# A change to a kernel

A Trainium2 kernel in raw Bass. Each change is traced through the code before it is run; then its result is given, and at the end why.

## The inputs

From the reference program:

~~~python
D_MODEL = 1024
BATCH = 1
SEQ = 256
DEPTH = 2
CTX_LEN = 256
GRID_W = 64
HEAD_DIM = 64
SSM_WIDTH = 512
SSM_GROUP = 16
SSM_GROUPS = SSM_WIDTH // SSM_GROUP
SSM_STATE = 64
DT_MIN = 0.001
DT_MAX = 0.1
GQA_HEADS = 8
GQA_KV_HEADS = 2
GQA_WIDTH = GQA_HEADS * HEAD_DIM
GQA_KV_WIDTH = GQA_KV_HEADS * HEAD_DIM
NA_HEADS = 8
NA_WIDTH = NA_HEADS * HEAD_DIM
NA_WIN_H = 8
NA_WIN_W = 16
Q_BLOCK = 128
ROPE_BASE = 10000.0
N_BRANCH = 3
IN_WIDTHS = (SSM_WIDTH, GQA_WIDTH, GQA_KV_WIDTH, GQA_KV_WIDTH, NA_WIDTH, NA_WIDTH, NA_WIDTH, N_BRANCH * D_MODEL)
IN_WIDTH = sum(IN_WIDTHS)
N_EXPERTS = 16
N_EXPERT_GROUPS = 4
EXPERTS_PER_GROUP = N_EXPERTS // N_EXPERT_GROUPS
TOP_K = 2
EXPERT_FF = 512
NORM_EPS = 1e-6
kernel_name = "hybrid_s5_gqa_natten_moe_dit"
~~~

The reference program's inputs, by name, type and shape:

~~~text
x: float32 [1, 256, 1024]
c: float32 [1, 1024]
ctx: float32 [1, 256, 1024]
c_ctx: float32 [1024]
w_mod: float32 [2, 1024, 6144]
b_mod: float32 [2, 6144]
norm1_g: float32 [2, 1024]
norm2_g: float32 [2, 1024]
w_in: float32 [2, 1024, 5888]
ssm_lam_re: float32 [2, 2, 32, 64]
ssm_lam_im: float32 [2, 2, 32, 64]
ssm_log_dt: float32 [2, 2, 32]
ssm_b_re: float32 [2, 2, 32, 64, 16]
ssm_b_im: float32 [2, 2, 32, 64, 16]
ssm_c_re: float32 [2, 2, 32, 16, 64]
ssm_c_im: float32 [2, 2, 32, 16, 64]
ssm_d: float32 [2, 512]
ssm_w_glu: float32 [2, 512, 512]
gqa_q_norm_g: float32 [2, 64]
gqa_k_norm_g: float32 [2, 64]
na_rpb: float32 [2, 8, 15, 31]
w_branch: float32 [2, 3, 512, 1024]
w_out: float32 [2, 1024, 1024]
router_w: float32 [1024, 16]
router_b: float32 [16]
moe_w_gate: float32 [2, 16, 1024, 512]
moe_w_up: float32 [2, 16, 1024, 512]
moe_w_down: float32 [2, 16, 512, 1024]
final_norm_g: float32 [1024]
~~~

## The kernel

This version passes the check below. Parts that the changes do not touch are left out, as marked.

~~~python
import math
from contextlib import ExitStack
import numpy as np
import concourse.bass as bass
from concourse import mybir
F32 = mybir.dt.float32
ALU = mybir.AluOpType
ACT = mybir.ActivationFunctionType
AX = mybir.AxisListType
P = 128
D = 1024
KD = D // P
CTX, LAT = 256, 256
NTOK = CTX + LAT
LAYERS = 2
GRID_W = 64
GRID_H = LAT // GRID_W
HD = 64
HEADS = 8
WID = 512
KW = WID // P
WIN_W = 16
RPB_ROWS, RPB_COLS = 15, 31
RPB_PAD = 2 * GRID_W - 1
NGRP, GRP, NST = 32, 16, 64
STEP = P // GRP
NCH = NTOK // STEP
NCC = CTX // STEP
GQ = 4
NQ = NGRP // GQ
NPOS = STEP + 2
NB = NCH // STEP
NEXP, EGRP = 16, 4
EXP_GROUPS = NEXP // EGRP
KF = 4
EPS = 1e-6
FAR = 1e30
ROUND = 12582912.0
SLOT = 2048
RING = 6
NMOD = 12
MOD1 = 4
BS = 64
MAXBLK = 32
SHELVES = 3
def shelf(e):
    if e == NEXP - 1:
        return 1, NEXP // SHELVES
    return e % SHELVES, e // SHELVES
ON_RING = sum(shelf(e)[0] == 0 for e in range(NEXP))
def columns(*sizes):
    at, out = 0, {}
    for name, n in sizes:
        out[name] = slice(at, at + n)
        at += n
    return out, at
MISC, N_MISC = columns(("bmod", 48), ("n1", KD), ("n2", KD), ("qg", 1), ("kg", 1))
SSM, N_SSM = columns(("lre", NGRP), ("lim", NGRP), ("ldt", NGRP), ("bre", NGRP * GRP), ("bim", NGRP * GRP),
                     ("cre", NGRP * GRP), ("cim", NGRP * GRP))
CON, N_CON = columns(("ident", P), ("head_mean", P), ("model_mean", P), ("rot", P), ("cos", LAT), ("sin", LAT),
# ... lines 61 to 66 left out
PI_BELOW = 3.1415925
R_FIRST, R_SECOND, R_PICK, R_NONE = 20, 21, 22, 23
R_ROW, R_PART = 1, 4
BANKS = 4
def attention_pairs(layer):
    return [(br, i, q0, CTX if q0 < CTX else NTOK)
            for br in range(2) for i in range(KW) for q0 in range(0 if layer == 0 else CTX, NTOK, P)]
LAG = 3
AHEAD = 2
BRANCHES = (1, 2, 0)
IN_ROUND = {5: 0, 6: 1, 7: 2}
IN_STEP = {1: 3}
def mod_jobs(l, blocks):
    return [(l, kind, n) for n in blocks for kind in ("mr", "mc")]
def projections(l):
    return ([(l, "qa", m) for m in range(KW)] + [(l, "ka"), (l, "va")] + [(l, "kn", m) for m in range(2)] +
            [(l, "vn", m) for m in range(KW)] + [(l, "kn", m) for m in range(2, KW)] +
            [(l, "qn", m) for m in range(KW)])
IN_LOOP = 1 + NQ + 1 + AHEAD
def in_loop(fill, q):
    return fill[IN_LOOP:IN_LOOP + 2] if q == 0 else fill[IN_LOOP + 1 + q:IN_LOOP + 2 + q]
def mix_order():
    order = [("gate", hf, b, m) for hf in range(2) for b in BRANCHES for m in range(KW)]
    return order[:KW] + [("glu", m) for m in range(KW)] + order[KW:]
# ... lines 91 to 93 left out
    def projected(job):
        _, kind, m = (*job, 0)[:3]
        if kind in ("ka", "va"):
            return [(job, [("kv", 0)])]
        return [(job, [("vn", 0), ("vn", 1)] if kind == "vn" else [(kind, m // 2)])]
# ... lines 99 to 125 left out
    at = {name: i for i, name in enumerate(dict.fromkeys(n for _, names in steps for n in names))}
# ... lines 127 to 170 left out
JOB = tile_jobs()
AT, RELEASE = zip(*(slot_tables(l) for l in range(LAYERS)))
N_STATIC = [len(at) for at in AT]
FIRST = [sum(N_STATIC[k] + NEXP * RING for k in range(l)) for l in range(LAYERS)]
USED = [sum(N_STATIC[:l]) for l in range(LAYERS)]
class Link:
    def __init__(self, eng, sem):
        self.eng, self.sem, self.n = eng, sem, 0
    def __call__(self, ins, more=0):
        self.n += 1
        ins.then_inc(self.sem, 1)
        self.eng.wait_ge(self.sem, self.n + more)
def spread(ap, axis, n):
    v = ap.unsqueeze(axis)
    shape = list(v.shape)
    shape[axis] = n
    return v.broadcast_to(shape)
def backbone(nc, xT, wpack, misc, ssm, dskip, rpb, const, outT):
    ctx = ExitStack()
    with ctx:
        def sb(name, shape):
            return ctx.enter_context(nc.sbuf_tensor(name, shape, F32))
        def sem(name):
            return ctx.enter_context(nc.semaphore(name))
        def sems(name, n):
            return [sem(f"{name}{i}") for i in range(n)]
        u_dram = nc.dram_tensor("u_scratch", [STEP, KW, P, NCH], F32, kind="Internal").ap()
        y_dram = nc.dram_tensor("y_scratch", [STEP, KW, P, NCH], F32, kind="Internal").ap()
        sorted_in = nc.dram_tensor("sorted_in", [MAXBLK * BS, D], F32, kind="Internal").ap()
        sorted_out = nc.dram_tensor("sorted_out", [MAXBLK * BS, D], F32, kind="Internal").ap()
# ... lines 201 to 203 left out
        con = sb("con", [P, N_CON])
# ... lines 205 to 222 left out
        tab = ctx.enter_context(nc.sbuf_tensor("tab", [P, NEXP + 1], mybir.dt.int32))
        rows = ctx.enter_context(nc.sbuf_tensor("rows", [P, 2, NTOK // P], mybir.dt.int32))
        ARENA = 18944
        arena = sb("arena", [P, ARENA])
        def cut(start, shape, parts=P):
            n = int(np.prod(shape))
            assert start + n <= ARENA, (start, shape)
            v = arena[0:parts, start:start + n]
            if len(shape) > 1:
                names = "abcd"[:len(shape)]
                v = v.rearrange(f"p ({' '.join(names)}) -> p {' '.join(names)}", **dict(zip(names, shape)))
            return v, start + n
# ... lines 235 to 255 left out
        zs, _ = cut(SSM["bre"].start, [GQ, (2 * STEP - 1) * GRP], parts=GRP)
# ... lines 257 to 265 left out
        mg, _ = cut(a3, [KD, NTOK])
# ... lines 267 to 270 left out
        hot, hot_too = (rt.rearrange("p k t e -> p (k t e)")[:, k * 64:(k + 4) * 64]
                        .rearrange("p (t s) -> p t s", s=BS) for k in (8, 12))
        hrow, a7 = cut(a7, [D], parts=BS)
        hsT, a7 = cut(a7, [KD, BS])
        hid, a7 = cut(a7, [WID], parts=BS)
        hidT, a7 = cut(a7, [KF, BS])
        ysb, a7 = cut(a7, [WID])
        third = ARENA - 6 * SLOT
        ht, a7 = cut(a7, [NTOK // P, D])
        assert a7 <= third + SLOT
        flat = lambda v: v[:].rearrange("p k n -> p (k n)")
# ... lines 282 to 286 left out
        N_EARLY = [0, 2]
        N_READY = [3, RING]
        pair_rows = [[twin[t][:, j * D:(j + 1) * D] for t in range(NTOK // P)] for j in range(2)]
        tile_ps = ctx.enter_context(nc.psum_tensor("tile_ps", [P, BANKS, 512], F32))
        turn_ps = ctx.enter_context(nc.psum_tensor("turn_ps", [P, 2, 512], F32))
        out_ps = ctx.enter_context(nc.psum_tensor("out_ps", [P, 2, 512], F32))
        gu_bank = [tile_ps[:, 0, 0:256], turn_ps[:, 0, 0:256]]
        hid_bank = [tile_ps[:, 2, 0:2 * BS], turn_ps[:, 1, 0:2 * BS]]
        rows_bank, y_bank = tile_ps[:, 1, :], tile_ps[:, 3, :]
        const_in = sem("const_in")
        slot_in = sems("slot_in", RING)
        slot_used = sem("slot_used")
        tile_full, tile_free = sems("tile_full", BANKS), sems("tile_free", BANKS)
        turn_full, turn_free = sems("turn_full", 2), sems("turn_free", 2)
        out_full, out_free = sems("out_full", 2), sems("out_free", 2)
        dve_link, act_link, pool_link = sem("dve_link"), sem("act_link"), sem("pool_link")
        csil_zero, csil_done, mod_done = sem("csil_zero"), sem("csil_done"), sem("mod_done")
        sq_done, hx_done, h_done, h_odd = sem("sq_done"), sem("hx_done"), sem("h_done"), sem("h_odd")
        ssm_in = sem("ssm_in")
        u_out, ug_in, y_out, y_in = sem("u_out"), sem("ug_in"), sem("y_out"), sem("y_in")
        wm_done, carried = sem("wm_done"), sem("carried")
        trig_in, trig_out = sem("trig_in"), sem("trig_out")
        pow_done, cp_done, zd_done, tm_in = sem("pow_done"), sem("cp_done"), sem("zd_done"), sem("tm_in")
        qsq_done, qnorm_done, rope_done = sem("qsq_done"), sem("qnorm_done"), sem("rope_done")
        bias_in = sem("bias_in")
        max_done, inv_done, prob_done = sem("max_done"), sem("inv_done"), sem("prob_done")
        gelu_done, glu_done, mix_done = sem("gelu_done"), sem("glu_done"), sem("mix_done")
        re_done, chosen, route_done = sem("re_done"), sem("chosen"), sem("route_done")
        twin_in, rest_in = sems("twin_in", RING), sems("rest_in", RING)
        spread_out, filled, hot_done = sem("spread_out"), sem("filled"), sem("hot_done")
        per_block = lambda name: [sem(f"{name}_{l}") for l in range(LAYERS)]
        hrow_in, turned_in, hsT_done = per_block("hrow_in"), per_block("turned_in"), per_block("hsT_done")
        gu_full, sg_done, hid_done = per_block("gu_full"), per_block("sg_done"), per_block("hid_done")
        turned_hid, hidT_done = per_block("turned_hid"), per_block("hidT_done")
        down_full, y_taken, rows_out = per_block("down_full"), per_block("y_taken"), per_block("rows_out")
        rows_in = sems("rows_in", NTOK // P)
        half_sum, pair_sum, turned_sum, moe_done = (
            sem("half_sum"), sem("pair_sum"), sem("turned_sum"), sem("moe_done"))
        fin_done, stored = sem("fin_done"), sem("stored")
        def c(name):
            return con[:, CON[name]]
        def s_(name):
            return sm[:, SSM[name]]
        def bank(job):
            return tile_ps[:, JOB[job] % BANKS, :]
        def wait_full(eng, job, beyond=0):
            n = JOB[job]
            eng.wait_ge(tile_full[n % BANKS], n // BANKS + 1 + beyond)
        def wait_taken(eng, job, beyond=0):
            n = JOB[job]
            eng.wait_ge(tile_free[n % BANKS], n // BANKS + 1 + beyond)
        def wait_bank(pe, job, beyond=0):
            n = JOB[job]
            if n >= BANKS:
                pe.wait_ge(tile_free[n % BANKS], n // BANKS + beyond)
        def full(job, ins):
            ins.then_inc(tile_full[JOB[job] % BANKS], 1)
        def free(job, ins):
            ins.then_inc(tile_free[JOB[job] % BANKS], 1)
        def static_loads(l, p):
            return (N_STATIC[l] - 1 - p) // RING + 1
        def loads_before(l, p):
            return sum(static_loads(k, p) + ON_RING for k in range(l))
        def before(eng, e):
            return eng.value_load(tab[0:1, e:e + 1], min_val=min(e, 1) * e, max_val=MAXBLK - 1)
        def shelf_slots(l, e):
            return (ring_slots, twin, rest_of[l])[shelf(e)[0]]
        def shelf_in(l, e, n):
            on, turn = shelf(e)
            if on == 0:
                return slot_in[n], 16 * (loads_before(l, n) + static_loads(l, n) + turn + 1)
            per_layer = sum(shelf(k)[0] == on for k in range(NEXP))
            return (twin_in, rest_in)[on - 1][n], 16 * (l * per_layer + turn + 1)
# ... lines 360 to 367 left out
        def _(sp):
            sp.dma_start(con[:], const_dram).then_inc(const_in, 16)
            sp.dma_start(mis[:], misc.rearrange("l p n -> p l n")).then_inc(const_in, 16)
            sp.dma_start(x[:], xT.rearrange("(k p) n -> p k n", p=P)).then_inc(const_in, 16)
            def load(dst, arrived, n):
                src = wpack[n].rearrange("p (k n) -> p k n", k=dst.shape[1]) if len(dst.shape) == 3 else wpack[n] if isinstance(n, int) else wpack[bass.ds(n, 1)].rearrange("a p n -> (a p) n")
                sp.dma_start(dst, src).then_inc(arrived, 16)
# ... lines 375 to 418 left out
            sp.wait_ge(stored, 16 * KD)
        @block.tensor
        def _(pe):
            def mm(out, lhsT, rhs, start=True, stop=True):
                return nc.tensor.matmul(out, lhsT, rhs, start=start, stop=stop)
            def slot(l, name, parts=KD):
                n = AT[l][name]
                pe.wait_ge(slot_in[n % RING], 16 * (loads_before(l, n % RING) + n // RING + 1))
                return ring[:, n % RING, :].rearrange("p (k n) -> p k n", k=parts)
            def begin_job(job, ins, l=None):
                n = RELEASE[job[0] if l is None else l].get(job, 0)
                if n:
                    ins.then_inc(slot_used, n)
            def product(job, terms, out=None, begin=True, end=True):
                if begin:
                    wait_bank(pe, job)
                out = bank(job) if out is None else out
                for k, (lhsT, rhs) in enumerate(terms):
                    ins = mm(out, lhsT, rhs, k == 0, k == len(terms) - 1)
                    if k == 0 and begin:
                        begin_job(job, ins)
                if end:
                    full(job, ins)
            def mean_square(job, total, nn, c0):
                wait_bank(pe, job)
                for k in range(KD):
                    pe.wait_ge(sq_done, nn * KD + k + 1)
                    g = k % 4
                    ins = mm(bank(job)[32 * g:32 * g + 32, c0:], c("thirty"), h[:, k, c0:], k < 4, k >= 4)
                    if k == 0 and job[0] < LAYERS:
                        begin_job(job, ins)
                full(job, ins)
                wait_bank(pe, total)
                wait_taken(pe, job)
                full(total, mm(bank(total)[:, c0:], c("model_mean"), qsq[:, c0:]))
            def project(job, w, m, src, c0):
                product(job, [(w[:, k, m * P:(m + 1) * P], src[:, k, c0:]) for k in range(w.shape[1])],
                        bank(job)[:, c0:])
            def modulation(l, n, during):
                job = (l, "mr", n)
                wait_bank(pe, job)
                for half in range(2):
                    w = slot(during, ("mod", l, n, half), 4)
                    for k in range(4):
                        ins = mm(bank(job)[32 * k:32 * k + 32, :], csil[:, 4 * half + k, :], w[:, k, :],
                                 half == 0, half == 1)
                        if k == 0:
                            begin_job((*job, half), ins, during)
                full(job, ins)
            def modulation_columns(l, n):
                wait_taken(pe, (l, "mr", n))
                job = (l, "mc", n)
                wait_bank(pe, job)
                for t in range(4):
                    ins = mm(bank(job)[:, 2 * t:2 * t + 2], mrow[:, t * P:(t + 1) * P], c("rows"))
                full(job, ins)
            def projection(job, c0):
# ... lines 476 to 486 left out
                    for n in range(2):
                        w = slot(l, ("vn", n))
                        product(job, [(h[:, k, m * P:(m + 1) * P], w[:, k, :]) for k in range(KD)],
                                bank(job)[:, n * 256:(n + 1) * 256], n == 0, n == 1)
            pe.wait_ge(const_in, 48)
            pe.wait_ge(csil_done, 1)
            for l in range(LAYERS):
                c0 = 0 if l == 0 else CTX
                mean_square((l, "ms1"), (l, "ms1_sum"), 2 * l, 0)
                if l == 0:
                    for n in range(MOD1):
                        modulation(0, n, 0)
                        modulation_columns(0, n)
                for m in range(KW):
                    if m == 0:
                        w = slot(l, ("u", 0))
                        wait_bank(pe, (l, "u", 0))
                        for k in range(KD):
                            pe.wait_ge(h_done, 2 * l * KD + k + 1)
                            if k % 2:
                                pe.wait_ge(h_odd, 2 * l * (KD // 2) + k // 2 + 1)
                            ins = mm(bank((l, "u", 0)), w[:, k, 0:P], h[:, k, :], k == 0, k == KD - 1)
                            if k == 0:
                                begin_job((l, "u", 0), ins)
# ... lines 511 to 515 left out
                for q in range(NQ + 1):
                    if q < NQ:
                        pe.wait_ge(wm_done, l * NQ + q + 1)
                        for r in range(2):
                            job = (l, "wt", q, r)
                            wait_bank(pe, job)
                            for g in range(GQ):
                                ins = nc.tensor.transpose(bank(job)[:, g * P:(g + 1) * P],
                                                          wm[:, r, g].rearrange("p j h -> p (j h)"), c("ident"))
                            full(job, ins)
                    if q:
# ... lines 527 to 532 left out
                        for g in range(GQ):
                            for r in range(2):
                                ins = mm(bank(job)[:, (r * GQ + g) * NCH:(r * GQ + g + 1) * NCH], wt[:, r, g, :],
                                         ug[:, o * GQ + g, :])
                        full(job, ins)
# ... lines 538 to 542 left out
                for q in range(NQ + 1):
# ... lines 544 to 555 left out
                    if q:
# ... lines 557 to 562 left out
                        for g in range(GQ):
                            G = o * GQ + g
# ... lines 565 to 595 left out
                for n in range(len(us) + LAG + 1):
# ... lines 597 to 608 left out
                    if LAG <= n < len(us) + LAG:
                        N, nk = n_before[l] + n - LAG, us[n - LAG][3]
                        for half in range(2):
# ... lines 612 to 614 left out
                            for t in range(nk // P):
                                ins = nc.tensor.transpose(turn_ps[:, half, t * P:(t + 1) * P],
                                                          probs[:, N % (LAG + 1), half, t * P:(t + 1) * P], c("ident"))
                            ins.then_inc(turn_full[half], 1)
                    if early:
                        modulation_columns(l + 1, IN_STEP[n])
                    if n > LAG:
                        N, (br, i, q0, nk) = n_before[l] + n - LAG - 1, us[n - LAG - 1]
                        O = (l * 2 + br) * KW + i
# ... lines 624 to 627 left out
                        for t in range(nk // P):
                            for half in range(2):
                                a = half * HD
                                v = va[:, t, a:a + HD] if br == 0 else vn[:, t, i * P + a:i * P + a + HD]
                                ins = mm(out_ps[a:a + HD, O % 2, q0:q0 + P], v, pt[:, N % 2, half, t, :],
                                         t == 0, t == nk // P - 1)
                                if (q0, t) == (NTOK - P, nk // P - 1):
# ... lines 635 to 646 left out
                            pe.wait_ge(glu_done, (l + 1) * KW)
                        else:
                            for O in ((l * 2 + b) * KW - 2, (l * 2 + b) * KW - 1):
                                pe.wait_ge(out_free[O % 2], O // 2 + 1)
                    project((l, "br", hf, b, m), slot(l, ("br", hf, b), KW), m, bo[b], c0)
                pe.wait_ge(mix_done, (l + 1) * 4 * KW)
                for m in range(KD):
                    project((l, "wo", m), slot(l, ("wo", m // 2)), m % 2, mg, c0)
                mean_square((l, "ms2"), (l, "ms2_sum"), 2 * l + 1, c0)
                job = (l, "rt")
                wait_bank(pe, job)
                for k in range(KD):
                    pe.wait_ge(h_done, (2 * l + 1) * KD + k + 1)
                    if c0 == 0 and k % 2:
                        pe.wait_ge(h_odd, (2 * l + 1) * (KD // 2) + k // 2 + 1)
                    g = k % 4
                    ins = mm(bank(job)[32 * g:32 * g + 32, c0:], c("rw")[:, k * 32:(k + 1) * 32], h[:, k, c0:], k < 4, k >= 4)
                full(job, ins)
                tiles = range(c0 // P, NTOK // P)
                wait_taken(pe, job)
                job = (l, "rt_sum")
                for t in tiles:
                    product(job, [(qsq[:, t * P:(t + 1) * P], c("pick"))],
                            bank(job)[:, t * NEXP:(t + 1) * NEXP], t == tiles[0], t == tiles[-1])
                for t in tiles:
                    for n in range(2):
                        job = (l, "ht", t, n)
                        wait_bank(pe, job)
                        for k in range(4):
                            ins = nc.tensor.transpose(bank(job)[:, k * P:(k + 1) * P],
                                                      h[:, 4 * n + k, t * P:(t + 1) * P], c("ident"))
                        full(job, ins)
                pe.wait_ge(chosen, l + 1)
                job = (l, "rank")
                wait_bank(pe, job)
                blocks = len(tiles) + 1
                pick = rt[:, R_PICK:R_NONE + 1].rearrange("p k t e -> p (k t) e")[:, tiles[0]:tiles[0] + blocks]
                out = bank(job)[:, 0:blocks * NEXP]
                mm(out, c("before"), pick, True, False)
                for n in range(len(tiles)):
                    after = blocks - 1 - n
                    ins = mm(out[:, (n + 1) * NEXP:], c("model_mean"), spread(pick[:, n], 1, after), False, n == len(tiles) - 1)
                full(job, ins)
                for j in [(l, "rank")] + [(l, "ht", t, n) for t in tiles for n in range(2)]:
                    wait_taken(pe, j)
                pe.wait_ge(route_done, l + 1)
                def turn_rows(ks):
                    for k in ks:
                        ins = nc.tensor.transpose(rows_bank[:, k * BS:(k + 1) * BS], hrow[:, k * P:(k + 1) * P],
                                                  c("ident")[0:BS, 0:BS])
                    return ins
                def turn_hidden(half):
                    for f in (0, 1):
                        ins = nc.tensor.transpose(hid_bank[half][:, f * BS:(f + 1) * BS],
                                                  hid[:, (2 * half + f) * P:(2 * half + f + 1) * P],
                                                  c("ident")[0:BS, 0:BS])
                    ins.then_inc(turned_hid[l], 1)
                def arrived(e, n):
                    pe.wait_ge(*shelf_in(l, e, n))
                    slot = shelf_slots(l, e)[n]
                    return slot if len(slot.shape) == 3 else slot.rearrange("p (k n) -> p k n", k=KD if n < 4 else 2)
                def gate_up(e, r, half):
                    wg, wu = (arrived(e, half * 2 + n) for n in range(2))
                    for k in range(KD):
                        if half == 1 and k == KD - 1:
                            pe.wait_ge(hrow_in[l], r * 16 + 16)
                        g = mm(gu_bank[half][BS:P], hsT[:, k], wg[:, k], k == 0, k == KD - 1)
                        if half == 1 and k == KD - 1:
                            pe.wait_ge(hid_done[l], r * 2 + 1)
                        u = mm(gu_bank[half][0:BS], hsT[:, k], wu[:, k], k == 0, k == KD - 1)
                    g.then_inc(gu_full[l], 1)
                    u.then_inc(gu_full[l], 1)
                def down(e, r, half):
                    wd = arrived(e, 4 + half)
                    pe.wait_ge(hidT_done[l], r * 2 + (half + 1))
                    for f in range(2):
                        for n in range(2):
                            if (half, f, n) == (0, 1, 1):
                                pe.wait_ge(hid_done[l], r * 2 + 2)
                            ins = mm(y_bank[n * BS:(n + 1) * BS], hidT[:, 2 * half + f],
                                     wd[:, f, n * 512:(n + 1) * 512], half + f == 0, half + f == 2)
                            if half + f == 2:
                                ins.then_inc(down_full[l], 1)
                pe.wait_ge(hot_done, l + 1)
                for k in range(KD):
                    for n in range(len(tiles)):
                        ins = mm(rows_bank[:, k * BS:(k + 1) * BS], ht[:, n, k * P:(k + 1) * P], hot[:, n, :],
                                 n == 0, n == len(tiles) - 1)
                ins.then_inc(turned_in[l], 1)
                now = 0
                for e in range(NEXP):
                    after = before(pe, e + 1)
                    with pe.Fori(now, after) as r:
                        pe.wait_ge(hsT_done[l], r + 1)
                        gate_up(e, r, 0)
                        gate_up(e, r, 1)
                        turn_hidden(0)
                        turn_rows(range(4))
                        pe.wait_ge(y_taken[l], r + 1)
                        down(e, r, 0)
                        turn_hidden(1)
                        turn_rows(range(4, KD)).then_inc(turned_in[l], 1)
                        down(e, r, 1)
                    now = after
                for n, t in enumerate(tiles):
                    at = l * NTOK // P + n
                    pe.wait_ge(pair_sum, at + 1)
                    if n >= 2:
                        pe.wait_ge(moe_done, l * NTOK // P + n - 1)
                    for k in range(KD):
                        ins = nc.tensor.transpose((turn_ps, out_ps)[n % 2][:, k // 4, k % 4 * P:(k % 4 + 1) * P],
                                                  pair_rows[1][t][:, k * P:(k + 1) * P], c("ident"))
                    ins.then_inc(turned_sum, 1)
            mean_square((LAYERS, "ms"), (LAYERS, "ms_sum"), 2 * LAYERS, CTX)
        @block.scalar
        def _(act):
            A = nc.scalar.activation
            link = Link(act, act_link)
            def copy(job, out, src):
                wait_full(act, job)
                free(job, nc.scalar.copy(out, src))
            def squares(nn, c0, ready):
                for k in range(KD):
                    ready(k)
                    A(h[:, k, c0:], x[:, k, c0:], ACT.Square).then_inc(sq_done, 1)
            def root(job, c0):
                wait_full(act, job)
                free(job, A(rstd[:, c0:], bank(job)[:, c0:], ACT.Sqrt, bias=c("eps")))
            def modulate(nn, which, c0):
                for k in range(KD):
                    act.wait_ge(hx_done, nn * KD + k + 1)
                    for s in range(c0 // CTX, 1 if c0 == 0 and k % 2 else 2):
                        ins = A(h[:, k, s * CTX:(s + 1) * CTX], h[:, k, s * CTX:(s + 1) * CTX], ACT.Identity,
                                scale=amuls[:, nn // 2, which, k, s:s + 1],
                                bias=mods[:, nn // 2, 3 * which, k, s:s + 1])
                    ins.then_inc(h_done, 1)
            def copy_rows(l, n):
                at = mod_order.index((l, n))
                if at:
                    wait_full(act, (*mod_order[at - 1][:1], "mc", mod_order[at - 1][1]))
                copy((l, "mr", n), mrow[:], bank((l, "mr", n)))
            def copy_projection(job, c0):
                l, kind, m = (*job, 0)[:3]
                if kind == "qa":
                    copy(job, qa[:, m, c0:], bank(job)[:, c0:])
                elif kind == "ka":
                    copy(job, ka[:], bank(job))
# ... lines 794 to 802 left out
            def time_steps(l):
                act.wait_ge(ssm_in, 32 * (l + 1))
                A(t8[:, 0], s_("ldt"), ACT.Exp).then_inc(trig_out, 1)
            def trigonometry(l):
                act.wait_ge(trig_in, 2 * l + 1)
                A(t8[:, 1], t8[:, 1], ACT.Exp).then_inc(trig_out, 1)
                act.wait_ge(trig_in, 2 * l + 2)
                A(t8[:, 4], t8[:, 2], ACT.Sin).then_inc(trig_out, 1)
                A(t8[:, 5], t8[:, 2], ACT.Sin, scale=0.5).then_inc(trig_out, 1)
            def load_bias(l, r):
                line = (l * GRID_H + r) * HEADS * GRID_H
                act.dma_start(
                    bias[(r % 2) * GRID_W:(r % 2 + 1) * GRID_W, r // 2].rearrange("p h r c -> p (h r) c"),
                    bass.AP(tensor=rpb.tensor, offset=line * GRID_W * RPB_PAD + GRID_W - 1,
                            ap=[[RPB_PAD - 1, GRID_W], [GRID_W * RPB_PAD, HEADS * GRID_H], [1, GRID_W]]))\
                    .then_inc(bias_in, 16)
            def head_squares(l, m, c0):
                t = c0 if m < KW else 0
                src = qa[:, m, t:] if m < KW else ka[:, t:]
                if m == 0:
                    for i in range(KW):
                        wait_taken(act, (l, "qa", i))
                    wait_taken(act, (l, "ka"))
                else:
                    wait_full(act, (l, "qk_ms", m - 1))
                A(qsq[:, t:], src, ACT.Square).then_inc(qsq_done, 1)
            def load_ssm(l):
                act.dma_start(sm, ssm[l]).then_inc(ssm_in, 16)
                act.dma_start(dsk.rearrange("p a b -> p (a b)"), dskip[l]).then_inc(ssm_in, 16)
# ... lines 832 to 835 left out
            for l in range(LAYERS):
# ... lines 837 to 903 left out
                for n in range(len(us) + LAG + 2):
# ... lines 905 to 929 left out
                    B = n - LAG - 2
                    if B >= 0 and us[B][2] == NTOK - P:
                        br, i = us[B][0:2]
                        O = (l * 2 + br) * KW + i
                        act.wait_ge(out_full[O % 2], 2 * (O // 2 + 1))
                        nc.scalar.copy(bo[1 + br][:, i, c0:], out_ps[:, O % 2, c0:]).then_inc(out_free[O % 2], 1)
                act.wait_ge(y_in, 16 * KW * (l + 1))
                for t in range(KW):
# ... lines 938 to 951 left out
                    free(job, A(sig[:, n % 2, c0:], bank(job)[:, c0:], ACT.Sigmoid))
                squares(2 * l + 1, c0, lambda k: wait_taken(act, (l, "wo", k)))
                root((l, "ms2_sum"), c0)
                modulate(2 * l + 1, 1, c0)
                wait_taken(act, (l, "rt_sum"))
                A(rt[:, 3, c0 // P:], rt[:, 2, c0 // P:], ACT.Exp).then_inc(re_done, 1)
                for t in range(c0 // P, NTOK // P):
                    for n in range(2):
                        copy((l, "ht", t, n), ht[:, t - c0 // P, n * 512:(n + 1) * 512], bank((l, "ht", t, n)))
                act.wait_ge(route_done, l + 1)
                act.wait_ge(filled, 32)
                with act.Fori(0, before(act, NEXP)) as r:
                    for half in range(2):
                        act.wait_ge(gu_full[l], r * 4 + (2 * half + 2))
                        A(hid[:, half * 256:(half + 1) * 256], gu_bank[half][BS:P], ACT.Silu).then_inc(sg_done[l], 1)
                    for half in range(2):
                        act.wait_ge(turned_hid[l], r * 2 + (half + 1))
                        nc.scalar.copy(hidT[:, 2 * half:2 * half + 2].rearrange("p k n -> p (k n)"), hid_bank[half])\
                            .then_inc(hidT_done[l], 1)
                    act.wait_ge(rows_out[l], r * 32 + 32)
                    act.wait_ge(down_full[l], r * 2 + 2)
                    nc.scalar.copy(ysb, y_bank).then_inc(y_taken[l], 1)
                    act.wait_ge(y_taken[l], r + 2)
                    for n in range(2):
                        act.dma_start(sorted_out[bass.ds(r * BS, BS)][:, n * 512:(n + 1) * 512],
                                      ysb[n * BS:(n + 1) * BS]).then_inc(rows_out[l], 16)
                for n, t in enumerate(range(c0 // P, NTOK // P)):
                    act.wait_ge(rows_in[t], 32 * (l + 1 if t >= CTX // P else 1))
# ... lines 980 to 983 left out
        def into_steps(dve, link, l, q):
            job = (l, "st", q)
            gs = slice(q * GQ, (q + 1) * GQ)
            v = bank(job).rearrange("p (r g b j) -> p r g b j", r=2, g=GQ, b=NB)
            wait_full(dve, job)
            half = NB // 2
            dve.tensor_copy(st[0:NST, 1:, :, gs].rearrange("p j r g b -> p r g b j"), v[0:NST])
            for a in (slice(0, half), slice(half, NB)):
                for r in range(2):
                    ins = dve.tensor_copy(st[NST:P, 1:, r, gs, a].rearrange("p j g b -> p g b j"), v[NST:P, r, :, a][:, :, ::-1, ::-1])
            free(job, ins)
        @block.vector
        def _(dve):
            link = Link(dve, dve_link)
            TT, TS, STT, CP = dve.tensor_tensor, dve.tensor_scalar, dve.scalar_tensor_tensor, dve.tensor_copy
            def angles(l):
                lre, lim = s_("lre"), s_("lim")
                dt, er, th, n = (t8[:, k] for k in range(4))
                dve.wait_ge(ssm_in, 32 * (l + 1))
                dve.wait_ge(trig_out, 4 * l + 1)
                TT(er, lre, dt, ALU.mult).then_inc(trig_in, 1)
                link(TT(th, lim, dt, ALU.mult))
                link(TS(n, th, 1 / (2 * math.pi), ROUND, ALU.mult, ALU.add))
                link(TS(n, n, ROUND, None, ALU.subtract))
                for part in (TWO_PI_1, TWO_PI_2, TWO_PI_3):
                    link(STT(th, n, -part, th, ALU.mult, ALU.add))
                TS(th, th, PI_BELOW, -PI_BELOW, ALU.min, ALU.max).then_inc(trig_in, 1)
            def discretise(l):
# ... lines 1012 to 1048 left out
                F, B = slice(0, NST), slice(NST, P)
                link(CP(pww[F], pw[F, :, 0:STEP][:, :, ::-1]))
                link(CP(pww[B], pw[B, :, 0:STEP]))
            def powers(v):
                for n in (1, 2, 4):
                    lo, hi = slice(1, n + 1), slice(n + 1, 2 * n + 1)
                    fr, fi = spread(v[:, 0, n], 1, n), spread(v[:, 1, n], 1, n)
                    tp = sst.rearrange("p a b g n -> p (a b g n)")[:, 0:n * NGRP].rearrange("p (n g) -> p n g", n=n)
                    link(TT(v[:, 0, hi], v[:, 0, lo], fr, ALU.mult))
                    link(TT(tp, v[:, 1, lo], fi, ALU.mult))
                    link(TT(v[:, 0, hi], v[:, 0, hi], tp, ALU.subtract))
                    link(TT(v[:, 1, hi], v[:, 0, lo], fi, ALU.mult))
                    link(TT(tp, v[:, 1, lo], fr, ALU.mult))
                    link(TT(v[:, 1, hi], v[:, 1, hi], tp, ALU.add))
            def readout_powers(l):
                F, B = slice(0, NST), slice(NST, P)
                for d, at in ((F, slice(0, STEP + 1)), (B, slice(1, NPOS))):
                    for r, sign in ((0, 1.0), (1, -1.0)):
                        src = pw[d, r] if d is F else pw[d, r][:, ::-1]
                        ins = TS(pws[d, r, at], src, sign, None, ALU.mult)
                        if (d, r) == (B, 1):
                            ins.then_inc(pow_done, 1)
                        else:
                            link(ins)
            def both_parts(v, re, im):
                link(CP(v[:, 0], spread(re, 1, 2)))
                link(TS(v[:, 1, 0], im, -1.0, None, ALU.mult))
                link(CP(v[:, 1, 1], im))
            def carry_powers():
                both_parts(a8s, pw[:, 0, STEP], pw[:, 1, STEP])
                link(dve.memset(pwb[:, 0, 0], 1.0))
                link(dve.memset(pwb[:, 1, 0], 0.0))
                link(CP(pwb[:, :, 1], pw[:, :, STEP]))
                powers(pwb)
                both_parts(a64s, pwb[:, 0, STEP], pwb[:, 1, STEP])
            def step(nxt, now, factors, tmp):
                TT(tmp[0], now, factors[0], ALU.mult)
                link(TT(tmp[1], now[:, ::-1], factors[1], ALU.mult))
                link(TT(nxt, nxt, tmp[0], ALU.add))
                link(TT(nxt, nxt, tmp[1], ALU.add))
            def readout_rows(l, q):
                if q:
                    dve.wait_ge(tm_in, 16 * STEP * (l * NQ + q))
                job = (l, "z", q, 1)
                back = bank(job)[0:GRP].rearrange("p (g n) -> p g n", g=GQ)
                mid = slice((STEP - 1) * GRP, STEP * GRP)
                wait_full(dve, job)
                CP(zs[:, :, 0:(STEP - 1) * GRP], back[:, :, 0:(STEP - 1) * GRP]).then_inc(zd_done, 1)
                wait_taken(dve, (l, "z", q, 0))
                free(job, TT(zs[:, :, mid], zs[:, :, mid], back[:, :, mid], ALU.add))
                wait_taken(dve, job)
                TT(zs[:, :, mid], zs[:, :, mid], dsk[:, q * GQ:(q + 1) * GQ, :], ALU.add).then_inc(zd_done, 1)
            def scan_blocks(l):
                factors = [spread(a8s[:, k], 3, NB) for k in range(2)]
                for j in range(1, STEP):
                    step(st[:, j + 1], st[:, j], factors, [sst[:, k] for k in range(2)])
                readout_rows(l, 0)
                for b in range(1, NB - 1):
                    step(into[:, :, :, b], into[:, :, :, b - 1], [a64s[:, k] for k in range(2)],
                         [sst[:, k, :, :, 0] for k in range(2)])
# ... lines 1109 to 1125 left out
            def rms(nn, job, total, c0):
                wait_full(dve, job)
                free(job, CP(qsq[:, c0:], bank(job)[:, c0:]))
                wait_taken(dve, total)
                link(dve.reciprocal(rstd[:, c0:], rstd[:, c0:]))
            def normalise(nn, c0):
                for k in range(KD):
                    TT(h[:, k, c0:], x[:, k, c0:], rstd[:, c0:], ALU.mult).then_inc(hx_done, 1)
            def route(l, c0):
                t0 = c0 // P
                T = NTOK // P - t0
                R = lambda k, n=NEXP: rt[:, k, t0:, 0:n]
                col = lambda k: rt[:, k, t0:, 0:1]
                def wide(v, n):
                    return v.broadcast_to([P, T, n])
                TG = T * EXP_GROUPS
# ... lines 1142 to 1209 left out
                link(TT(hot_too[:, 0:T], slots, wide(col(R_ROW + 1), BS), ALU.is_equal))
                TT(hot[:, 0:T], hot[:, 0:T], hot_too[:, 0:T], ALU.add).then_inc(hot_done, 1)
            def modulation_block(l, n):
                job = (l, "mc", n)
# ... lines 1214 to 1225 left out
            for l in range(LAYERS):
# ... lines 1227 to 1238 left out
                def copy_input(m):
                    job = (l, "u", m)
                    wait_full(dve, job)
                    free(job, CP(up[:, m].rearrange("p (j c) -> p j c", j=STEP),
                                 bank(job).rearrange("p (c j) -> p j c", j=STEP)))
# ... lines 1244 to 1302 left out
                for n in range(len(us) + LAG + 1):
                    if n < len(us):
                        br, i, q0, nk = us[n]
                        N = n_before[l] + n
# ... lines 1307 to 1362 left out
                for m in range(KD):
                    job = (l, "wo", m)
                    wait_full(dve, job)
                    for s in segs:
                        t = slice(s * CTX, (s + 1) * CTX)
                        ins = STT(x[:, m, t], bank(job)[:, t], mod[:, 2, m, s:s + 1], x[:, m, t], ALU.mult, ALU.add)
                    free(job, ins)
                for m in range(KD):
                    wait_taken(dve, (l, "wo", m))
                rms(2 * l + 1, (l, "ms2"), (l, "ms2_sum"), c0)
                normalise(2 * l + 1, c0)
                route(l, c0)
                T = (NTOK - c0) // P
                def copy_rows_in(r):
                    dve.wait_ge(turned_in[l], r + 1)
                    CP(hsT.rearrange("p k n -> p (k n)"), rows_bank).then_inc(hsT_done[l], 1)
                copy_rows_in(0)
                with dve.Fori(0, before(dve, NEXP)) as r:
                    for half in range(2):
                        dve.wait_ge(sg_done[l], r * 2 + (half + 1))
                        v = hid[:, half * 256:(half + 1) * 256]
                        TT(v, gu_bank[half][0:BS], v, ALU.mult).then_inc(hid_done[l], 1)
                    copy_rows_in(r + 1)
                def add_rows(n):
                    at = l * NTOK // P + n
                    t = c0 // P + n
                    dve.wait_ge(turned_sum, at + 1)
                    for k in range(KD):
                        xt = x[:, k, t * P:(t + 1) * P]
                        ins = STT(xt, (turn_ps, out_ps)[n % 2][:, k // 4, k % 4 * P:(k % 4 + 1) * P],
                                  mod[:, 5, k, t * P // CTX:t * P // CTX + 1], xt, ALU.mult, ALU.add)
                    ins.then_inc(moe_done, 1)
# ... lines 1395 to 1408 left out
        def _(pool):
            link = Link(pool, pool_link)
            TT = pool.tensor_tensor
            def modulate_odd(nn, which):
                pool.wait_ge(mod_done, nn + 1)
                for k in range(1, KD, 2):
                    pool.wait_ge(hx_done, nn * KD + k + 1)
                    v = h[:, k, CTX:]
                    pool.tensor_scalar(v, v, amuls[:, nn // 2, which, k, 1:2], mods[:, nn // 2, 3 * which, k, 1:2],
                                       ALU.mult, ALU.add).then_inc(h_odd, 1)
# ... lines 1419 to 1421 left out
            for l in range(LAYERS):
# ... lines 1423 to 1460 left out
                for t in tiles:
                    for n in range(2):
                        wait_taken(pool, (l, "ht", t, n))
                    for j in range(2):
                        pool.indirect_dma_start(sorted_in, bass.IndirectOffsetOnAxis(ap=rows[:, j, t:t + 1], axis=0),
                                                ht[:, t - c0 // P, :], None).then_inc(spread_out, 16)
                pool.wait_ge(spread_out, 16 * n_spread[l])
                n_blocks = before(pool, NEXP)
                with pool.Fori(1, n_blocks + 1) as r:
                    pool.wait_ge(turned_in[l], r)
                    pool.dma_start(hrow, sorted_in[bass.ds(r * BS, BS)]).then_inc(hrow_in[l], 16)
                pool.wait_ge(hrow_in[l], n_blocks * 16)
                pool.wait_ge(rows_out[l], n_blocks * 32 + 32)
# ... lines 1474 to 1479 left out
def constants(c, c_ctx, router_w, router_b, final_norm_g):
# ... lines 1481 to 1494 left out
    by_channel = np.tile(np.repeat(ang[:, :, None, :], 2, 2).transpose(0, 2, 3, 1).reshape(HD, LAT), (2, 1))
# ... lines 1496 to 1517 left out
    def by_col(w):
        n = w.shape[1] // 256
        return w.reshape(KD, P, n, 256).transpose(2, 1, 0, 3).reshape(n, P, SLOT)
    def by_half(w):
        n = w.shape[1] // 512
        return w.reshape(KW, P, n, 512).transpose(2, 1, 0, 3).reshape(n, P, SLOT)
    def by_block(w):
        n = w.shape[1] // 512
        return w.reshape(2, 4, P, n, 512).transpose(3, 0, 2, 1, 4).reshape(2 * n, P, SLOT)
# ... lines 1527 to 1554 left out
def kernel(x, c, ctx, c_ctx, w_mod, b_mod, norm1_g, norm2_g, w_in,
# ... lines 1556 to 1565 left out
    tiles = lambda v: np.asarray(v).reshape(LAYERS, -1, P).transpose(0, 2, 1)
    twice = lambda v: np.tile(np.asarray(v), (1, P // HD))[:, :, None]
# ... lines 1568 to 1587 left out
    for name, a in lay.items():
        arrays[f"in_{name}"] = np.ascontiguousarray(a)
        args.append(nc.dram_tensor(f"in_{name}", a.shape, F32, kind="ExternalInput").ap())
    args.append(nc.dram_tensor("outT", (D, LAT), F32, kind="ExternalOutput").ap())
# ... lines 1592 to 1595 left out
~~~

## The check

Each version is built for the chip and then run in the instruction-level simulator with its race detector on. The run must end, and the outputs must be finite and agree with the reference within bounds. A version can fail by a data race, a semaphore race, a deadlock, NaN or inf, wrong values, a read of memory that it has not written, or a refusal by the build. The simulator fills memory that was never written with NaN and refuses most reads of bytes that still belong to an earlier tile. The race detector takes semaphore waits and drains, with what follows from them, as order. Queue order serves between TensorE's matmuls and transposes, except in the row-tile case below; on another engine it does not order a compute instruction's write after an earlier compute instruction's read, whatever the distance. It also counts as data races, when nothing orders them, two engines on one PSUM bank and 32-partition quadrant, reads included; two matmuls from different row tiles of one tiling mode into one bank and quadrant; and two Pool instructions in which different Q7 cores both read or both write the same 16 partitions, the cores being counted from each operand's start partition. A wait on an engine's compute instruction covers its earlier compute instructions. Most reads of SBUF or PSUM bytes last written under another tensor's name are refused, padding included.

## Change 1, to the kernel above

~~~diff
--- before.py
+++ after.py
@@ -314,6 +314,7 @@
         re_done, chosen, route_done = sem("re_done"), sem("chosen"), sem("route_done")
         twin_in, rest_in = sems("twin_in", RING), sems("rest_in", RING)
         spread_out, filled, hot_done = sem("spread_out"), sem("filled"), sem("hot_done")
+        first_full, first_done = sem("first_full"), sem("first_done")
         per_block = lambda name: [sem(f"{name}_{l}") for l in range(LAYERS)]
         hrow_in, turned_in, hsT_done = per_block("hrow_in"), per_block("turned_in"), per_block("hsT_done")
         gu_full, sg_done, hid_done = per_block("gu_full"), per_block("sg_done"), per_block("hid_done")
@@ -451,6 +452,9 @@
                 wait_bank(pe, total)
                 wait_taken(pe, job)
                 full(total, mm(bank(total)[:, c0:], c("model_mean"), qsq[:, c0:]))
+            def warm(n):
+                for _ in range(n):
+                    mm(out_ps[:, 0, :], c("ident"), x[:, 0, :])
             def project(job, w, m, src, c0):
                 product(job, [(w[:, k, m * P:(m + 1) * P], src[:, k, c0:]) for k in range(w.shape[1])],
                         bank(job)[:, c0:])
@@ -493,6 +497,8 @@
             for l in range(LAYERS):
                 c0 = 0 if l == 0 else CTX
                 mean_square((l, "ms1"), (l, "ms1_sum"), 2 * l, 0)
+                if l:
+                    warm(7)
                 if l == 0:
                     for n in range(MOD1):
                         modulation(0, n, 0)
@@ -653,6 +659,7 @@
                 for m in range(KD):
                     project((l, "wo", m), slot(l, ("wo", m // 2)), m % 2, mg, c0)
                 mean_square((l, "ms2"), (l, "ms2_sum"), 2 * l + 1, c0)
+                warm(6 if l == 0 else 4)
                 job = (l, "rt")
                 wait_bank(pe, job)
                 for k in range(KD):
@@ -676,6 +683,7 @@
                             ins = nc.tensor.transpose(bank(job)[:, k * P:(k + 1) * P],
                                                       h[:, 4 * n + k, t * P:(t + 1) * P], c("ident"))
                         full(job, ins)
+                warm(2)
                 pe.wait_ge(chosen, l + 1)
                 job = (l, "rank")
                 wait_bank(pe, job)
@@ -727,11 +735,18 @@
                                      wd[:, f, n * 512:(n + 1) * 512], half + f == 0, half + f == 2)
                             if half + f == 2:
                                 ins.then_inc(down_full[l], 1)
+                warm(4 if l == 0 else 3)
                 pe.wait_ge(hot_done, l + 1)
+                for n in range(len(tiles)):
+                    for half in range(2):
+                        ins = mm(y_bank[half * BS:(half + 1) * BS], hot[:, n, :], ht[:, n, half * 512:(half + 1) * 512],
+                                 n == 0, n == len(tiles) - 1)
+                ins.then_inc(first_full, 1)
+                pe.wait_ge(first_done, l + 1)
                 for k in range(KD):
-                    for n in range(len(tiles)):
-                        ins = mm(rows_bank[:, k * BS:(k + 1) * BS], ht[:, n, k * P:(k + 1) * P], hot[:, n, :],
-                                 n == 0, n == len(tiles) - 1)
+                    a = slice(k // 4 * BS, (k // 4 + 1) * BS)
+                    ins = nc.tensor.transpose(rows_bank[:, k * BS:(k + 1) * BS], ysb[a, k % 4 * P:(k % 4 + 1) * P],
+                                              c("ident")[a, a])
                 ins.then_inc(turned_in[l], 1)
                 now = 0
                 for e in range(NEXP):
@@ -748,6 +763,7 @@
                         turn_rows(range(4, KD)).then_inc(turned_in[l], 1)
                         down(e, r, 1)
                     now = after
+                warm(13)
                 for n, t in enumerate(tiles):
                     at = l * NTOK // P + n
                     pe.wait_ge(pair_sum, at + 1)
@@ -1376,6 +1392,8 @@
                 def copy_rows_in(r):
                     dve.wait_ge(turned_in[l], r + 1)
                     CP(hsT.rearrange("p k n -> p (k n)"), rows_bank).then_inc(hsT_done[l], 1)
+                dve.wait_ge(first_full, l + 1)
+                CP(ysb, y_bank).then_inc(first_done, 1)
                 copy_rows_in(0)
                 with dve.Fori(0, before(dve, NEXP)) as r:
                     for half in range(2):
~~~

### Trace

1. The diff by hunk, facts only.
 - Semaphores `first_full` and `first_done` are added, one each for both layers.
 - `warm(n)` is added: n matmuls of `c("ident")` by `x[:, 0, :]`, 512 columns, into `out_ps[:, 0, :]`.
 - `warm(7)` comes after `ms1` when l=1.
 - `warm(6)` or `warm(4)` comes after `ms2`.
 - `warm(2)` comes before the `chosen` wait.
 - `warm(4)` or `warm(3)` comes before the `hot_done` wait. The one-step product into `rows_bank` (tile_ps bank 1) is replaced by a product into `y_bank` (tile_ps bank 3), a wait on `first_done`, and eight transposes from `ysb` into `rows_bank`.
 - `warm(13)` comes after the block loops.
 - DVE gains a wait on `first_full` and a copy of `y_bank` into `ysb`, both ahead of `copy_rows_in(0)`.

2. `warm(7)`, l=1. Does DVE still read out_ps bank 0? At the end of layer 0, tiles n=1 and n=3 go to `out_ps`, and `add_rows` reads them and increments `moe_done`. In front of `warm(7)` stands `mean_square`, which waits `sq_done` up to 2·8+8=24. Those squares read all 512 columns of x, so they need every `add_rows`. Act's `ready` argument for this call is among the lines left out, but warm reads the same x that those squares read. The next writer of out_ps is PE itself, in attention. Nothing new appears here.

3. `warm(6)` and `warm(4)` after `ms2`. Has Act finished copying `out_ps` to `bo`? The branch projections wait `out_free[O % 2] >= O // 2 + 1` for the last two O of each attention branch. For l=0, b=2 those are O=6 and 7, both with threshold 4. That covers every copy. x[:, 0, :] was last written by the DVE `wo` step, and `squares` waits `wait_taken(act, (l, "wo", k))` before PE sees `sq_done`. Closed on both operands.

4. `warm(2)`, `warm(4)`/`warm(3)` and `warm(13)`. Nobody reads out_ps between the attention phase and `add_rows(1)`. PE transposes into out_ps for n=1 after `warm(13)`, on its own queue with full-height tiles. DVE's next write of x is in `add_rows(0)`, behind `turned_sum`. That increment sits on a PE instruction later than `warm(13)`, so the x reads are covered. Operands: K=128, M=128, N=512 fp32, exactly one bank, with start and stop both true.

5. First product, new form. `hot[:, n, :]` is [128, 64] and `ht[:, n, half*512:...]` is [128, 512]. The output is [64, 512] at partitions 0-63 for half 0 and 64-127 for half 1. The order in layer 0 is (n=0,h0), (0,h1), (1,h0), ..., (3,h1); in layer 1 it is n=0,1. Could the second half's `start` at n=0 erase the first half's written-bits? The Trainium skill's PSUM page puts the cleared region at bank × written quadrants: half 0 covers quadrants 0-1 and half 1 covers 2-3. They are separate. Both use K=128, one row tile.

6. Is bank 3 free at that point? PE has run `wait_taken` for `rank` and for every `ht` job: eight in layer 0, four in layer 1. The table that numbers the jobs is partly left out, but the last jobs before the blocks are exactly these. `hot` is ready through `hot_done`. `ht` is ready because Act's copies carry the frees PE waited for.

7. DVE copy into `ysb`. `ins.then_inc(first_full, 1)` sits on the last product, so it covers the earlier ones; the values are 1 then 2, against waits `l + 1`. DVE reads 128 × 512 of `y_bank`, all of it written. `first_done` becomes 1 then 2, against `l + 1`. Cycle? PE waits for DVE and DVE waits for an earlier PE increment; DVE issued `hot_done` in `route` before it. No cycle.
 Is `ysb` still read by layer 0's store DMAs when l=1 writes it? Pool waits `rows_out[l] >= n_blocks*32+32`, then the gathered rows feed `pair_sum` and PE, before layer 1 begins. Act's later `nc.scalar.copy(ysb, y_bank)` waits `down_full`, which PE issues after its ysb reads. The region's other earlier tenants are in cut lines that are not printed.

8. Act in the loop and `y_bank`: `down` writes it first after `y_taken >= 1`, and PE has already passed `first_done`, so DVE's read has ended. The first `y_taken` increment is in lines left out and is not altered.

9. The transposes, values. `rows_bank[:, k*64:(k+1)*64]` takes `ysb[a, (k%4)*128:...]`, with a=0:64 for k=0..3 and a=64:128 for k=4..7. Row a + s of ysb column c holds feature half·512+c of slot s, so k=4 gives features 512..639, as wanted. `c("ident")[a, a]` is partitions 64-127 and columns 64-127 for k≥4, a true 64 × 64 identity. Both inputs start on the same partition. The values match the old product.

10. The transposes, placement in the array. Each has a contraction of 64 rows, and the row position comes from where the operands start in SBUF:
 - k=0..3: operand partitions 0-63, row tile 0, output [128, 64].
 - k=4..7: operand partitions 64-127, row tile 64, output [128, 64].
 All eight write `rows_bank`, tile_ps bank 1, on partitions 0-127, so all four quadrants. k=3 writes columns 192-255 and k=4 writes 256-319: disjoint columns, same bank and quadrants. Does anything stand between k=3 and k=4? The loop body holds only `a = slice(...)` and `nc.tensor.transpose(...)`; the only wait, `first_done`, is before the loop, and the increment of `turned_in[l]` is after it.
 The skill's PSUM page says different row tiles may not access one PSUM bank at the same time and that software must keep them apart; two such writes raised a collision. Queue order does not serve across row tiles under the check either.

11. Could the older code have had this pattern, clearing the suspicion? `turn_rows` uses `hrow`, made with `parts=BS`, and `c("ident")[0:BS, 0:BS]`: row tile 0 every time. `turn_hidden` likewise uses partitions 0-63. The replaced product used K=128. The mixture of row tiles 0 and 64 in one bank with no wait between them is new with this loop, and reachable in both layers regardless of data.

12. Weighing. Every warm call, the two semaphores, the `ysb` copy and the values close on printed lines or nearly so. The transposes k=0..3 against k=4..7 in tile_ps bank 1 are unordered row tiles in the same bank and quadrants, met at the first block of layer 0 on every schedule. No build rule against these operands appears, and the numbers would otherwise be right. The forecast is a data race of the PSUM bank kind.

Verdict before the run: it fails with a data race (chance of passing: 5 in 100).

### Result

The version failed with a data race.

~~~text
PsumBankConflict: PSUM bank conflict (core 0): PE WRITE(tile_ps) and the earlier PE WRITE(tile_ps) both use PSUM bank 1, partitions 0-31, and nothing orders them: the earlier instruction is PE instruction #1757 and engine PE is only synchronized with PE instructions through #1753. PSUM collision: two Tensor Engine matmuls from different row tiles (stationary operands at SBUF partitions 0 and 64, tiling mode 64x128) write the same PSUM bank quadrant (partitions 0-127 and 0-127) without ordering. The PE array runs different row tiles of one tiling mode concurrently; on trn2 this is NRT error 1004 (PSUM_COLLISION) at 4 or more fp32 columns per matmul and silently wrong sums at 1-2 columns.
Prior Instruction I-3337 :  PE Matmult out=[dt.float32@tile_ps_set+704:[[2048, 128], [1, 64]]] in=[dt.float32@con_set:[[1643, 64], [1, 64]], dt.float32@arena_set+4224:[[18944, 64], [1, 128]]] start_tensor_calc=True stop_tensor_calc=True is_transpose=True tile_size=(64, 128) tile_position=(0, 0) 
Current Instruction I-3338 :  PE Matmult out=[dt.float32@tile_ps_set+768:[[2048, 128], [1, 64]]] in=[dt.float32@con_set+105216:[[1643, 64], [1, 64]], dt.float32@arena_set+1216256:[[18944, 64], [1, 128]]] start_tensor_calc=True stop_tensor_calc=True is_transpose=True tile_size=(64, 128) tile_position=(64, 0) 
~~~

## Trying a fix

Step 10 found it: I-3337 at tile position (0, 0) is k=3 and I-3338 at (64, 0) is k=4, both in `tile_ps` bank 1. The repair can remove the mixed row tiles; contracting all 128 rows needs no extra wait or bank.

~~~diff
--- before.py
+++ after.py
@@ -746,6 +746,5 @@
                 for k in range(KD):
                     a = slice(k // 4 * BS, (k // 4 + 1) * BS)
-                    ins = nc.tensor.transpose(rows_bank[:, k * BS:(k + 1) * BS], ysb[a, k % 4 * P:(k % 4 + 1) * P],
-                                              c("ident")[a, a])
+                    ins = mm(rows_bank[:, k * BS:(k + 1) * BS], ysb[:, k % 4 * P:(k % 4 + 1) * P], c("ident")[:, a])
                 ins.then_inc(turned_in[l], 1)
                 now = 0
~~~

Each product now contracts 128 partitions, so one row tile serves all eight. `c("ident")[:, a]` selects rows `a` of `ysb`, giving the same [128, 64] blocks; the other rows are written and add zeros. Each product is its own start and stop, with no partial sum to lose. The main remaining risk is the earlier DVE write to `ysb`, whose older arena tenants are in left-out lines. Chance of passing: 83 in 100.

The patched version failed with a data race.

~~~text
RaceCondition: Single-core race (core 0)
READ(x) without proper synchronization with prior op WRITE(x) that updates rest_in1 to 96, but this READ only waited on rest_in1 >= 80. The prior op is SDMA packets on HWDGE queue of SP (qSPDynamicHW) engines 0,1,2,3,4,5,6,7,8,9,10,11,12,13,14,15 (#222 on engine 0).
Prior Instruction I-541 :  SP DMACopy out=[dt.float32@x_set:[[4096, 128], [512, 8], [1, 256]]] in=[dt.float32@in_wpack_set+58982400:[[256, 1024], [1, 1], [1, 256]]] queue=qSPDynamicHW mode=Copy oob_is_err=True cce_op=AluOpType.bypass single_packet=False ant_dge_precooked=False  update:S[rest_in1]+=16
Current Instruction I-6846 :  PE Matmult out=[dt.float32@out_ps_set:[[1024, 128], [1, 512]]] in=[dt.float32@x_set:[[4096, 128], [1, 512]], dt.float32@con_set:[[1643, 128], [1, 128]]] start_tensor_calc=True stop_tensor_calc=True tile_size=(128, 128) tile_position=(0, 0) 
~~~

### A second try, on top of the first

The PSUM fault is gone; the message shows a fault it hid. In layer 1, SP's I-541 loads a weight tile into `x` from column 0: eight chunks, 256 columns each. By `shelf_in`, five experts per layer use `rest_in`, so layer 1's first, expert 2, raises `rest_in1` to 16·(5+0+1)=96. PE has waited only for 80, layer 0's last. I-6846 is a `warm` matmul: 512 columns into `out_ps` from `x[:, 0, :]`. That takes the context columns as well, which layer 1 reuses for weights before `arrived(2, 1)` waits. Steps 2 to 4 considered only compute writers. The repair needs a 512-column operand that nobody overwrites. A wait for 96 would tie warming to a load; repeating `ident`, already the other operand, mends every call at once.

~~~diff
--- before.py
+++ after.py
@@ -455,5 +455,5 @@
             def warm(n):
                 for _ in range(n):
-                    mm(out_ps[:, 0, :], c("ident"), x[:, 0, :])
+                    mm(out_ps[:, 0, :], c("ident"), spread(c("ident"), 1, 4))
             def project(job, w, m, src, c0):
                 product(job, [(w[:, k, m * P:(m + 1) * P], src[:, k, c0:]) for k in range(w.shape[1])],
~~~

Every `warm` now reads only `ident`, loaded before PE's `const_in` wait and needed by the last transposes, so no weight load can meet it. The broadcast [128, 4, 128] operand into a flat 512-column output has the form already used for `rank`. `out_ps` keeps the order given by `sq_done` and `out_free`. What remains is layer 1's DVE write to `ysb`, whose ordering rests partly on left-out lines. Chance of passing: 85 in 100.

The patched version passed the check.

The pass bears out both causes: the eight 128-row products keep to one row tile, and no `warm` call reads `x`. It also bears out the early `ysb` write in layer 1. It cures both faults without a new wait, and every `warm` call stays. Given up are the eight transposes, now selections by matmul. The load of the second fault and its target are in left-out lines, and the message supplies both; the patched version was not run on a chip.

## Why change 1 failed

Two rules decide the case. By the Trainium skill's PSUM page, software must keep writes from different row tiles to one bank and quadrant apart in time. Before the change the bank was safe: the replaced product contracted 128 rows, and `turn_rows` keeps to partitions 0-63.

The second: a read of a buffer lent out for a weight load must be ordered with that load, for example behind the wait for its completion or ahead of it with the load's issuer waiting for the read. The skill's DMA page adds that the data has landed only once the completion semaphore's full count arrives. Before the change, no printed PE line read `x` except as weights through `arrived`; `warm` bypassed it.

On a chip the first fault would do harm: the skill's page and the message give error 1004 at 4 or more fp32 columns, and these write 64. The second would change no result on the printed lines, since the `warm` product is overwritten before `out_ps` is read. No chip run is shown.

The trace in hindsight. The forecast was right for the first failure. Step 10 decided it, and step 11 rightly cleared `turn_rows`. The trace missed the second fault. Step 3's "Closed on both operands" is false for layer 1, and so is step 4's "so the x reads are covered": both looked at compute writers of `x` and left out SP, which lends its context columns to weights. Step 12's "close on printed lines or nearly so" fails with them. The second message does not say which layer 1 `warm` call it met. Step 2's "Nothing new appears here" leaves out SP as well; whether the load can meet `warm(7)` turns on SP's wait, which is in left-out lines. Steps 2, 6, 7 and 8 lean in part on left-out lines: Act's `ready` argument, the job numbering, earlier tenants of the `ysb` bytes and the first `y_taken` increment. The first run stopped in layer 0's first such loop, so it tested none of the later calls. The patched version passes through both layers with every `warm` write to `out_ps` and the early copy into `ysb` kept, which agrees with what those steps say of `out_ps`, bank 3 and `ysb`.

To carry over. When a change brings in matmuls or transposes that contract fewer than 128 rows, list the start partition of every stationary and moving operand; if two of one tiling mode differ and their outputs share a PSUM bank and quadrant, look for a wait that covers the earlier one, or an explicit drain, between those two instructions. For every operand that a change newly reads, even for a result nobody uses, list every writer of its bytes, DMA loads included, and look for what orders each with the read.
